# A change to a kernel

A Trainium2 kernel in Tile. Each change is traced through the code before it is run; then its result is given, and at the end why.

## The inputs

From the reference program:

~~~python
D_MODEL = 2048
BATCH = 1
SEQ = 512
DEPTH = 1
HEAD_DIM = 64
ATT_WIDTH = 1024
RWKV_WIDTH = 1024
MIX_WIDTH = ATT_WIDTH + RWKV_WIDTH
N_ATT_HEADS = ATT_WIDTH // HEAD_DIM
N_RWKV_HEADS = RWKV_WIDTH // HEAD_DIM
DIL_PATTERNS = ((128, 1), (512, 4), (2048, 16))
ATT_BLOCK = 128
ROPE_THETA = 10000.0
DECAY_LORA = 64
AAA_LORA = 64
GATE_LORA = 160
NORM_EPS = 1e-5
LNX_EPS = 64e-5
SHIFT_WIDTH = 3 * RWKV_WIDTH + DECAY_LORA + AAA_LORA + GATE_LORA
IN_WIDTH = 4 * ATT_WIDTH + SHIFT_WIDTH + RWKV_WIDTH
kernel_name = 'hymba_rwkv7_dilated_attention_hybrid'
_first_inputs = setup_inputs
_narrow_inputs = setup_inputs
~~~

The reference program's inputs, by name, type and shape:

~~~text
x: float32 [1, 512, 2048]
norm_g: float32 [1, 2048]
w_in: float32 [1, 2048, 8480]
shift_mu: float32 [1, 3360]
w0: float32 [1, 1024]
w2: float32 [1, 64, 1024]
a0: float32 [1, 1024]
a2: float32 [1, 64, 1024]
g2: float32 [1, 160, 1024]
k_k: float32 [1, 1024]
k_a: float32 [1, 1024]
r_k: float32 [1, 16, 64]
lnx_g: float32 [1, 1024]
lnx_b: float32 [1, 1024]
w_out: float32 [1, 2048, 2048]
final_g: float32 [2048]
~~~

## The kernel

This version passes the check below. Parts that the changes do not touch are left out, as marked.

~~~python
import math
from contextlib import ExitStack
import numpy as np
import concourse.bass as bass
import concourse.tile as tile
from concourse import mybir
from concourse.masks import make_identity
from concourse._compat import with_exitstack
F32 = mybir.dt.float32
F32R = mybir.dt.float32r
I32 = mybir.dt.int32
AF = mybir.ActivationFunctionType
ALU = mybir.AluOpType
AX = mybir.AxisListType
PSUM = bass.MemoryType.PSUM
DRAM = bass.MemoryType.DRAM
P = 128
T = 512
D = 2048
KT = D // P
NP = 8
C = 64
NCH = T // C
KAPPA = math.exp(-0.5)
EPS = 1e-5
LNX_EPS = 64e-5
VB = 352
PV = {}
# ... lines 29 to 33 left out
NPV = _o
class Model:
    def __init__(self):
        self.clock, self.ready, self.read = 0.0, {}, {}
    def after(self, outs, ins):
        t = 0.0
        for a in ins:
            t = max(t, self.ready.get(a.name, 0.0))
        for a in outs:
            t = max(t, self.ready.get(a.name, 0.0), self.read.get(a.name, 0.0))
        return t
    def done(self, t, outs, ins, latency):
        for a in ins:
            self.read[a.name] = max(self.read.get(a.name, 0.0), t)
        for a in outs:
            self.ready[a.name] = t + latency
class Engine:
    def __init__(self, model, eng, fixed, rate):
        self.model, self.eng, self.fixed, self.rate, self.busy = model, eng, fixed, rate, 0.0
    def cost(self, op, o, args):
        rate = self.rate
        if op == "reciprocal":
            rate = 0.0062
        elif op == "memset":
            return 0.04 + 0.0009 * math.prod(o.shape[1:])
        elif op in ("tensor_scalar", "tensor_copy") and self.fixed == 0.07:
            rate = 0.0006
        return self.fixed + rate * math.prod((args[0] if op == "tensor_reduce" else o).shape[1:])
    def __getattr__(self, op):
        fn = getattr(self.eng, op)
        def call(o, *args, **kw):
            m = self.model
            ins = [a for a in (*args, *kw.values()) if hasattr(a, "tensor")]
            start = max(self.busy, m.clock, m.after([o], ins))
            self.busy = start + self.cost(op, o, ins)
            m.done(self.busy, [o], ins, 0.12)
            return fn(o, *args, **kw)
        return call
    def when(self):
        return self.busy
class Tensor(Engine):
    def __init__(self, model, eng):
        super().__init__(model, eng, 0.0, 0.0)
        self.start = 0.0
    def __getattr__(self, op):
        fn = getattr(self.eng, op)
        def call(o, lhs, rhs, **kw):
            m = self.model
            rows = o.shape[0]
            load = rows * 0.00084
            passes = 2 if rhs.dtype != F32R and op == "matmul" else 1
            hold = math.prod(rhs.shape[1:]) * (1 if rhs.dtype == F32R else 2) / 2400
            if rows < P and o.offset >= 64 * 512:
                hold, passes = 0.02, 1
            w = max(m.after([], [lhs, rhs]), m.read.get(o.name, 0.0))
            for _ in range(passes):
                self.start = max(m.clock, self.start + load, w)
                m.clock = self.start + hold + 0.003
            m.done(m.clock, [o], [lhs, rhs], 0.2)
            return fn(o, lhs, rhs, **kw)
        return call
class Queue(Engine):
    def __init__(self, model, eng):
        super().__init__(model, eng, 0.47, 0.0)
    def dma_start(self, o, i):
        m = self.model
        self.busy = max(self.busy, m.clock, m.after([], [i]), m.read.get(o.name, 0.0)) + 0.47
        m.done(self.busy, [o], [i], 2.0 + math.prod(o.shape) / 90e3)
        return self.eng.dma_start(o, i)
@with_exitstack
def hymba_kernel(ctx: ExitStack, tc: tile.TileContext, xT, x, wa, wb, wo, pv, w2a2, g2, fg,
                 cst, rope, amask, bmask, out):
    nc = tc.nc
    ctx.enter_context(tc.manual_schedule())
    model = Model()
    V = Engine(model, nc.vector, 0.07, 0.00104)
    S = Engine(model, nc.scalar, 0.06, 0.00095)
    G = Engine(model, nc.gpsimd, 0.15, 0.0020)
    TE = Tensor(model, nc.tensor)
    Q = Queue(model, nc.sync)
    hp = ctx.enter_context(tc.tile_pool(name="hp", bufs=1))
    cp = ctx.enter_context(tc.tile_pool(name="cp", bufs=1))
    wp = ctx.enter_context(tc.tile_pool(name="wp", bufs=3))
    kp = ctx.enter_context(tc.tile_pool(name="kp", bufs=1))
    sp = ctx.enter_context(tc.tile_pool(name="sp", bufs=4))
    pm = ctx.enter_context(tc.tile_pool(name="pm", bufs=4, space=PSUM))
    pp = ctx.enter_context(tc.tile_pool(name="pp", bufs=4, space=PSUM))
    dp = ctx.enter_context(tc.tile_pool(name="dp", bufs=1, space=DRAM))
    K1N, K2N, K4N, RAWN, AHEAD = 6, 20, 9, 2, 2
    def k2(shape, name, dt=F32):
        return kp.tile(shape, dt, tag="k2", bufs=K2N, name=name)
    def k1(shape, name, dt=F32):
        return kp.tile(shape, dt, tag="k1", bufs=K1N, name=name)
    def k4(shape, name, dt=F32):
        return kp.tile(shape, dt, tag="k4", bufs=K4N, name=name)
    def ps(name, shape=(P, 512)):
        return pp.tile(list(shape), F32, tag="ps", name=name)
    def small(shape, name, bufs=12, dt=F32):
        return sp.tile(shape, dt, tag=f"s{shape[1]}", bufs=4 if shape[1] == 4 else bufs, name=name)
    pvt = cp.tile([P, NPV], F32, name="pvt")
    nc.scalar.dma_start(pvt, pv)
    def col(n, i):
        return pvt[:, PV[n] + i:PV[n] + i + 1]
    csts = cp.tile([P, 576], F32, name="csts")
    ident = csts[:, 0:128]
    qmask = csts[:, 128:192]
    fmask = csts[:, 192:320]
    gmask = [csts[:, 320:448], csts[:, 448:576]]
    bmt = cp.tile([P, 2 * P], F32, name="bmt")
    ones = k2([P, P], "ones")
    V.memset(ones, 1.0)
    bonesr = cp.tile([P, P], F32R, name="bonesr")
    hw0 = cp.tile([P, 16], F32, name="hw0")
    omu = cp.tile([P, 27], F32, name="omu")
    V.tensor_scalar(omu, pvt[:, 0:27], -1.0, 1.0, ALU.mult, ALU.add)
    warm = cp.tile([P, 1], F32, name="warm")
    S.activation(warm, ones[:, 0:1], AF.Tanh)
    hth, htl, normed = [], [], []
    rstd = cp.tile([P, T], F32, name="rstd")
    rtok = cp.tile([P, 4], F32, name="rtok")
    xt_b, xq_b, Lb = [], [], []
    def prologue():
        acc = k2([P, T], "acc")
        xs, sqs = [], []
        def load_x(k):
            xs.append(k2([P, T], f"xk{k}"))
            Q.dma_start(xs[k], xT[k])
        def square(k):
            if k == 0:
                sqs.append(xs[0])
                return
            sq = k2([P, T], f"xsq{k}")
            S.activation(sq, xs[k], AF.Square)
            G.tensor_tensor(acc, acc, sq, ALU.add)
        load_x(0)
        feed.load(0, 2)
        feed.load(1, 2)
        load_x(1)
        feed.load(0, 2)
        feed.load(1, 2)
        for k in range(KT):
            if k >= 2:
                load_x(k)
            if k in (6, 7):
                feed.load()
            hh = hp.tile([P, T], F32R, tag=f"hh{k}", name=f"hh{k}")
            hl = hp.tile([P, T], F32R, tag=f"hl{k}", name=f"hl{k}")
            S.activation(hh, xs[k], AF.Copy, scale=col("norm_g", k))
            V.scalar_tensor_tensor(hl, xs[k], col("norm_g", k), hh.bitcast(F32), ALU.mult, ALU.subtract)
            if k == 0:
                G.tensor_tensor(acc, xs[0], xs[0], ALU.mult)
            if k in (0, 2):
                feed.split(k // 2, 2, 0)
                feed.split(k // 2, 2, 1)
            if k >= 1:
                square(k)
            if k in (8, 9):
                feed.split(0)
                feed.split(1)
            hth.append(hh)
            htl.append(hl)
        Q.dma_start(csts, cst[:, 0:576])
        feed.load()
        feed.load()
        start(rms(acc), 0.916, acc)
        for i in range(2):
            xq_b.append(dp.tile([NCH, P, 32], F32, name=f"xq{i}"))
            xt_b.append(cp.tile([P, NCH, C], F32, name=f"xtf{i}"))
            Lb.append(cp.tile([P, NCH, P], F32, name=f"L{i}"))
        start(later(), 23.7)
    def later():
        bones = k2([P, P], "bones")
        Q.dma_start(bones, cst[:, 576:704])
        Q.dma_start(bmt, bmask)
        yield 1.59, bones
        V.tensor_copy(bonesr, bones)
        V.tensor_scalar(hw0, pvt[:, PV["w0"]:PV["w0"] + 16], 0.5, None, ALU.mult)
        for i in range(2):
            G.memset(xt_b[i], 0.0)
            G.tensor_copy(Lb[i][H[i], :, H[i]], ident[H[i], H[i]][:, None, :].to_broadcast([64, NCH, C]))
            yield 0.5, G
    def rms(acc):
        pr = ps("pr")
        for t in range(4):
            TE.matmul(pr[:, t:t + 1], acc[:, t * P:(t + 1) * P], ones[:, 0:1], start=True, stop=True)
        ms = small([P, 4], "ms")
        V.tensor_scalar(ms, pr[:, 0:4], 1.0 / D, EPS, ALU.mult, ALU.add)
        rs = yield from rsqrt(ms, "in")
        V.tensor_copy(rtok, rs)
        dg = k2([P, T], "dg")
        for t in range(4):
            V.tensor_scalar(dg[:, t * P:(t + 1) * P], ident, rtok[:, t:t + 1], None, ALU.mult)
        yield 1.266, dg
        prb = ps("prb")
        TE.matmul(prb, ones, dg, start=True, stop=True)
        V.tensor_copy(rstd, prb)
        normed.append(True)
    chunks = []
    extra = {3}
    class Feeder:
        def __init__(self):
            self.loaded = self.split_done = self.taken = 0
            self.raw, self.hl = {}, {}
        def load(self, i=None, nparts=1):
            part = 0
            if i is None:
                i = self.loaded
                if i >= len(chunks):
                    return
                self.loaded += 1
            elif i in self.raw:
                part = 1
            else:
                self.loaded += 1
            src, shape, name = chunks[i]
            n = shape[1] * shape[2]
            raw = self.raw.get(i) if part else wp.tile([P, 1024], F32, tag="raw", bufs=RAWN, name=f"raw{i}_{name}")
            dst = raw[:, :n].rearrange("p (a b) -> p a b", b=shape[2])
            w = shape[1] // nparts
            sl = slice(part * w, part * w + w)
            Q.dma_start(dst[:, sl, :], src[:, sl, :])
            self.raw[i] = raw
        def split(self, part, nparts=2, i=None):
            i = self.split_done if i is None else i
            if i >= len(chunks) or i not in self.raw:
                return
            src, shape, name = chunks[i]
            n = shape[1] * shape[2]
            if part == 0:
                if i in extra:
                    self.hl[i] = (k4([P, 1024], f"whi{i}", F32R), k4([P, 1024], f"wlo{i}", F32R))
                else:
                    self.hl[i] = (wp.tile([P, 1024], F32R, tag="whi", name=f"whi{i}"),
                                  wp.tile([P, 1024], F32R, tag="wlo", name=f"wlo{i}"))
            hi, lo = self.hl[i]
            sl = slice(part * n // nparts, (part + 1) * n // nparts)
            raw = self.raw[i]
            S.activation(hi[:, sl], raw[:, sl], AF.Copy)
            V.tensor_tensor(lo[:, sl], raw[:, sl], hi[:, sl].bitcast(F32), ALU.subtract)
            if part == nparts - 1:
                self.split_done += 1
                del self.raw[i]
        def get(self):
            i = self.taken
            self.taken += 1
            src, shape, name = chunks[i]
            n = shape[1] * shape[2]
            hi, lo = self.hl.pop(i)
            return (hi[:, :n].rearrange("p (a b) -> p a b", b=shape[2]),
                    lo[:, :n].rearrange("p (a b) -> p a b", b=shape[2]))
        def tick(self, j):
            if self.split_done < self.taken + AHEAD or self.split_done in extra:
                if j in (1, 3):
                    self.split(j // 2)
            if j == 4 and self.loaded < self.split_done + RAWN:
                self.load()
# ... lines 290 to 292 left out
    def wait_for(lat, *on):
        t = model.clock
        for x in on:
            t = max(t, x.when() if isinstance(x, Engine) else model.ready[x.name])
        return t + lat
    mark, credit, last, QUANT = [0.0], [0.0], [0.0], 0.18
    def pump():
        credit[0] = min(CAP, credit[0] + SHARE * (model.clock - mark[0]))
        mark[0] = model.clock
        if model.clock < last[0] + QUANT:
            return
        for s_ in sorted(sides, key=lambda s: (s[2], s[1])):
            while s_[1] <= model.clock and credit[0] > (-DEBT, 0, -99.0)[s_[2]]:
                t = model.clock
                try:
                    wait = next(s_[0])
# ... lines 309 to 311 left out
                finally:
                    credit[0] -= model.clock - t
                s_[1] = wait_for(*(wait if isinstance(wait, tuple) else (wait,)))
        if mark[0] != model.clock:
            last[0] = model.clock
        mark[0] = model.clock
    def first_evac(f, a):
        while not normed:
            yield 0.675
        f(a)
        yield 0.6
    def idle(us):
        model.clock += us
        pump()
    CAP, SHARE, DEBT = 0.8, 1.4, 2.4
    def start(gen, *wait, rank=1):
        sides.append([gen, wait_for(*(wait or (0.0,))), rank])
    def after(n, fn):
        deferred.append([n, fn])
    def step():
        for d_ in list(deferred):
            d_[0] -= 1
            if d_[0] <= 0:
                deferred.remove(d_)
                d_[1]()
        pump()
    items = []
    def add_a(nt, name, fn):
        for kc in range(2):
            chunks.append((wa[nt, :, kc * 8:kc * 8 + 8, :], (P, 8, P), name))
        items.append(("a", name, fn))
    def add_aa(nts, names, fns):
        for kc in range(2):
            for nt, name in zip(nts, names):
                chunks.append((wa[nt, :, kc * 8:kc * 8 + 8, :], (P, 8, P), name))
        items.append(("aa", names, fns))
    def add_v(b, fn):
        for kc in range(8):
            chunks.append((wb[b, :, kc * 2:kc * 2 + 2, :], (P, 2, VB), f"v{b}"))
        items.append(("v", b, fn))
    def add_o(nb, fn):
        for kc in range(8):
            chunks.append((wo[nb, :, kc * 2:kc * 2 + 2, :], (P, 2, 512), f"o{nb}"))
        items.append(("o", nb, fn))
    def add_half(nb, half, fn, last):
        for kc in range(4):
            if last:
                extra.add(len(chunks))
            chunks.append((wo[nb, :, kc * 4:kc * 4 + 4, half * 256:half * 256 + 256], (P, 4, 256), f"o{nb}{half}"))
        items.append(("t" if last else "h", nb, fn))
    def add_call(fn):
        items.append(("c", None, fn))
    def run_main():
        for kind, name, fn in items:
            if kind == "c":
                fn()
            elif kind == "a":
                acc_ps = pm.tile([P, T], F32, tag="mm", name=f"mm_{name}")
                for kc in range(2):
                    hi, lo = feed.get()
                    for kk in range(8):
                        k = kc * 8 + kk
                        TE.matmul(acc_ps, hi[:, kk, :], hth[k], start=(k == 0), stop=False)
                        step()
                        TE.matmul(acc_ps, hi[:, kk, :], htl[k], start=False, stop=False)
                        step()
                        TE.matmul(acc_ps, lo[:, kk, :], hth[k], start=False, stop=(k == KT - 1))
                        feed.tick(kk)
                        step()
                after(2, lambda f=fn, a=acc_ps: f(a))
            elif kind == "aa":
                accs = [pm.tile([P, T], F32, tag="mm", name=f"mm_{nm}") for nm in name]
                for kc in range(2):
                    hl = [feed.get() for _ in name]
                    for kk in range(8):
                        k = kc * 8 + kk
                        for i, (hi, lo) in enumerate(hl):
                            TE.matmul(accs[i], hi[:, kk, :], hth[k], start=(k == 0), stop=False)
                            step()
                            TE.matmul(accs[i], hi[:, kk, :], htl[k], start=False, stop=False)
                            step()
                            TE.matmul(accs[i], lo[:, kk, :], hth[k], start=False, stop=(k == KT - 1))
                            feed.tick((2 * kk + i) % 8)
                            step()
                for f, a in zip(fn, accs):
                    start(first_evac(f, a))
            elif kind == "h":
                accs = [pm.tile([P, 256], F32, tag="mm", name=f"mh{t}") for t in range(4)]
                for kc in range(4):
                    hi, lo = feed.get()
                    for kk in range(4):
                        k = kc * 4 + kk
                        for t in range(4):
                            tsl = slice(t * P, (t + 1) * P)
                            TE.matmul(accs[t], mh[k][:, tsl], hi[:, kk, :], start=(k == 0), stop=False)
                            TE.matmul(accs[t], mh[k][:, tsl], lo[:, kk, :], start=False, stop=False)
                            step()
                            TE.matmul(accs[t], ml[k][:, tsl], hi[:, kk, :], start=False, stop=(k == KT - 1))
                            feed.tick((kk * 4 + t) % 8)
                            step()
                after(2, lambda f=fn, a=accs: f(a))
            elif kind == "t":
                hl = [feed.get() for _ in range(4)]
                for t in range(4):
                    tsl = slice(t * P, (t + 1) * P)
                    a = pp.tile([P, 256], F32, tag="ps", name=f"mt{t}")
                    for k in range(KT):
                        hi, lo = (w[:, k % 4, :] for w in hl[k // 4])
                        TE.matmul(a, mh[k][:, tsl], hi, start=(k == 0), stop=False)
                        TE.matmul(a, mh[k][:, tsl], lo, start=False, stop=False)
                        TE.matmul(a, ml[k][:, tsl], hi, start=False, stop=(k == KT - 1))
                        step()
                    fn(t, a)
            else:
                n = VB if kind == "v" else 512
                while deferred and kind == "v":
                    deferred.pop(0)[1]()
                pool, tag = (pp, "ps") if kind == "o" and name % 2 else (pm, "mm")
                acc_ps = [pool.tile([P, 512], F32, tag=tag, name=f"m{kind}{name}{t}") for t in range(4)]
                hs_, ls_ = (hth, htl) if kind == "v" else (mh, ml)
                for kc in range(8):
                    hi, lo = feed.get()
                    for kk in range(2):
                        k = kc * 2 + kk
                        for t in range(4):
                            o = acc_ps[t][:, 0:n]
                            tsl = slice(t * P, (t + 1) * P)
                            TE.matmul(o, hs_[k][:, tsl], hi[:, kk, :], start=(k == 0), stop=False)
                            step()
                            TE.matmul(o, hs_[k][:, tsl], lo[:, kk, :], start=False, stop=False)
                            step()
                            TE.matmul(o, ls_[k][:, tsl], hi[:, kk, :], start=False, stop=(k == KT - 1))
                            feed.tick(kk * 4 + t)
                            step()
                after(2, lambda f=fn, a=acc_ps: f(a))
    def until(cond):
        while not cond():
            idle(0.2)
    def drain():
        while sides or deferred:
            step()
            idle(1.0)
    def shift_evac(src, mu, name, rows=P, scaled=True):
        u = k2([P, T + 1], f"u_{name}")
        G.memset(u[:rows, 0:1], 0.0)
        if scaled:
            V.tensor_tensor(u[:rows, 1:T + 1], src, rstd[:rows], ALU.mult)
        else:
            S.copy(u[:rows, 1:T + 1], src)
        d = k2([P, T], f"d_{name}")
        S.activation(d[:rows], u[:rows, 1:T + 1], AF.Copy, scale=omu[:rows, mu:mu + 1])
        V.scalar_tensor_tensor(d[:rows], u[:rows, 0:T], pvt[:rows, mu:mu + 1], d[:rows], ALU.mult, ALU.add)
        return d
    def flip_t(o, i, idn, row):
        if row == 0:
            TE.transpose(o, i, idn)
        else:
            TE.matmul(o, i, idn, start=True, stop=True)
    spill = {}
    def spill_out(key, t):
        d = dp.tile([P, T], F32, name=f"sp_{key}")
        Q.dma_start(d, t)
        spill[key] = d
    H = [slice(0, 64), slice(64, 128)]
    def evac(o, i, scale=None):
        if V.busy + 0.1 < S.busy:
            if scale is None:
                V.tensor_copy(o, i)
            else:
                V.tensor_scalar(o, i, scale, None, ALU.mult)
        elif scale is None:
            S.copy(o, i)
        else:
            S.activation(o, i, AF.Copy, scale=scale)
    state = {}
    scanned, solved, merged, built, half = set(), set(), set(), set(), {}
    def c3(t):
        return t.rearrange("p (c t) -> p c t", t=C)
    def hilo(src, name):
        hi = k2([P, T], f"h_{name}", F32R)
        lo = k2([P, T], f"l_{name}", F32R)
        S.activation(hi, src, AF.Copy)
        V.tensor_tensor(lo, src, hi.bitcast(F32), ALU.subtract)
        return hi, lo
    def blocks(dst, src, flip, name):
        z = k2([P, NCH, C], name)
        V.transpose(z.rearrange("p c t -> p (c t)"), src)
        yield 0.1, z
        for h in range(2):
            for i in range(2):
                for j in range(2):
                    if not flip and i == j:
                        continue
                    r = 64 * h + 32 * i
                    ro = 64 * (1 - h if flip else h) + 32 * j
                    evac(dst(h)[ro:ro + 32, :, 32 * i:32 * i + 32], z[r:r + 32, :, 32 * j:32 * j + 32])
                    yield 0.3
    wsp = {}
    def wprep(p):
        pc = slice(p * P, (p + 1) * P)
        wst = k1([P, 2, P], f"wst{p}")
        for h in range(2):
            Q.dma_start(wst[H[h]], w2a2[:, pc].rearrange("(j p) n -> p j n", j=2))
        yield 0.304, wst
        wsh = cp.tile([P, 2, P], F32R, tag="wsh", bufs=1, name=f"wsh{p}")
        wsl = cp.tile([P, 2, P], F32R, tag="wsl", bufs=1, name=f"wsl{p}")
        S.activation(wsh, wst, AF.Copy)
        yield 0.1, wsh
        V.tensor_tensor(wsl, wst, wsh.bitcast(F32), ALU.subtract)
        wsp[p] = (wsh, wsl)
    def pre(p, r, k, v):
        wsh, wsl = wsp.pop(p)
        kk = k2([P, T], f"kk{p}")
        S.activation(kk, k, AF.Copy, scale=col("k_k", p))
        sq = k2([P, T], f"sq{p}")
        S.activation(sq, kk, AF.Square)
        yield 0.0, sq
        zq = k2([P, T], f"zq{p}")
        V.transpose(zq, sq)
        rq, rt = (sp.tile([P, 32], F32, tag=n, bufs=1, name=f"{n}{p}") for n in ("rq", "rt"))
        G.memset(rq[:, 16:32], 0.0)
        V.tensor_reduce(rq[:, 0:16].rearrange("p (b c) -> p c b", b=2), zq.rearrange("p (c b s) -> p c b s", b=2, s=32), AX.X, ALU.add)
        V.transpose(rt, rq)
        yield 0.0, rt
        ssd = dp.tile([2, NCH, 2, 2, 32], F32, name=f"ssd{p}")
        for h in range(2):
            for i in range(2):
                for b in range(2):
                    r0 = 64 * h + 32 * i + 8 * b
                    Q.dma_start(ssd[i, :, h, b], rt[r0:r0 + 8])
        ssb = sp.tile([P, 2, 32], F32, tag="ssb", bufs=2, name=f"ssb{p}")
        for g in range(4):
            Q.dma_start(ssb[32 * g:32 * g + 32], ssd.rearrange("i c h b t -> (c h b) i t"))
        yield 0.0
        pw = ps(f"pw{p}")
        TE.matmul(pw, wsh[:, 0, :], tws[0], start=True, stop=False)
        TE.matmul(pw, wsl[:, 0, :], tws[0], start=False, stop=True)
        sw = k2([P, T], f"sw{p}")
        S.activation(sw, pw, AF.Tanh, bias=hw0[:, p:p + 1], scale=0.5)
        S.activation(sw, sw, AF.Copy, scale=0.5, bias=0.5)
        yield 1.0
        pa = ps(f"pa{p}")
        TE.matmul(pa, wsh[:, 1, :], tws[1], start=True, stop=False)
        TE.matmul(pa, wsl[:, 1, :], tws[1], start=False, stop=True)
        a = k2([P, T], f"a{p}")
        S.activation(a, pa, AF.Tanh, bias=hw0[:, 8 + p:9 + p], scale=0.5)
        S.activation(a, a, AF.Copy, scale=0.5, bias=0.5)
        cum = k2([P, T], f"cum{p}")
        for j in range(2):
            V.tensor_tensor_scan(cum[:, j * 256:j * 256 + 256], bmt, sw[:, j * 256:j * 256 + 256], 0.0, ALU.mult, ALU.add)
        yield 0.2, cum
        W = k2([P, NCH, C + 1], f"W{p}")
        G.memset(W[:, :, 0:1], 1.0)
        S.activation(W[:, :, 1:C + 1], c3(cum), AF.Exp, scale=-KAPPA)
        wi = k2([P, NCH, C], f"wi{p}")
        S.activation(wi, c3(cum), AF.Exp, scale=KAPPA)
        yield 0.1, W
        bt = k2([P, T], f"bt{p}")
# ... lines 570 to 572 left out
        V.tensor_tensor(c3(bt), c3(bt), wi, ALU.mult)
        wc = small([P, NCH], f"wc{p}")
        V.tensor_copy(wc[:, :, None], W[:, :, C:C + 1])
        yield 0.1, bt
# ... lines 577 to 590 left out
        md = dp.tile([NCH, P, 32], F32, name=f"md{p}")
        Q.dma_start(md.rearrange("c p t -> p c t"), mc)
        while p >= 1 and p - 1 not in solved:
            yield 0.5
        Mp = k4([P, 32, 32], f"Mp{p}")
# ... lines 596 to 598 left out
        rn2 = sp.tile([P, 32], F32, tag="rn2", bufs=2, name=f"rn2_{p}")
        V.tensor_tensor(rn2, ssb[:, 0, :], ssb[:, 1, :], ALU.add)
        V.tensor_scalar(rn2, rn2, 1e-24, None, ALU.max)
        V.reciprocal(rn2, rn2)
        start(subst(p, Mp, rn2), 0.06, Mp, rn2, rank=-1)
        V.tensor_scalar(a, a, -1.0, col("k_a", p), ALU.add, ALU.mult)
        V.scalar_tensor_tensor(k, a, 1.0, k, ALU.add, ALU.mult)
        rk = k2([P, T], f"rk{p}")
        V.scalar_tensor_tensor(rk, r, col("r_k", p), k, ALU.mult, ALU.mult)
# ... lines 608 to 616 left out
        spill_out(f"bn{p}", bn)
        while p >= 1 and p - 1 not in built:
            yield 0.5
        L = Lb
        X = [k4([P, NCH, P], f"X{h}_{p}") for h in range(2)]
# ... lines 622 to 626 left out
        FT = k4([P, NCH, P], f"FT{p}")
# ... lines 628 to 643 left out
        yield 0.2
        yield from blocks(lambda h: X[h][:, :, H[h]], bt, True, f"zb{p}")
        A = [k2([P, NCH, C], f"A{h}_{p}") for h in range(2)]
        yield from blocks(lambda h: A[h], v, True, f"zv{p}")
        for h in range(2):
            G.memset(A[h][H[h], 0, :], 0.0)
        state[p] = dict(X=X, L=L, FT=FT, A=A, xt=xt_b[p % 2], wc=wc)
        yield 0.5
    def subst(p, Mp, rn2):
        while p >= 1 and p - 1 not in solved:
            yield 0.287
        V.tensor_tensor(Mp, Mp, rn2[:, None, :].to_broadcast([P, 32, 32]), ALU.mult)
        XT = sp.tile([P, 8, 32], F32, tag="XT", bufs=1, name=f"XT{p}")
        tmp = sp.tile([P, 8, 32], F32, tag="Xtmp", bufs=1, name=f"Xtmp{p}")
# ... lines 658 to 662 left out
        for j in range(31):
            n = 31 - j
            G.tensor_tensor(tmp[:, :, j + 1:32], XT[:, :, j:j + 1].to_broadcast([P, 8, n]),
                            Mp[:, j, j + 1:32][:, None, :].to_broadcast([P, 8, n]), ALU.mult)
            G.tensor_tensor(XT[:, :, j + 1:32], XT[:, :, j + 1:32], tmp[:, :, j + 1:32], ALU.add)
            yield -1.5, G
        solved.add(p)
        xq = xq_b[p % 2]
        for g in range(4):
            Q.dma_start(xq.rearrange("c (q g s) t -> g (c q) s t", q=4, g=4)[g], XT[32 * g:32 * g + 32])
        start(merges(p), rank=0)
        start(build(p), rank=0)
        start(scan(p), rank=0)
    def merges(p):
        while p >= 2 and p - 2 not in scanned:
            yield 2.16
        mo, xt, xqv = half.pop(p), xt_b[p % 2], xq_b[p % 2].rearrange("c p t -> p c t")
# ... lines 680 to 683 left out
        yield 0.531, xd
        def merge(lhs, xs, tag, blocks):
            xn = k1([P, NCH, 32], f"xn{tag}{p}")
            V.transpose(xn.rearrange("p c t -> p (c t)"), xs.rearrange("p c t -> p (c t)"))
            yield 0.1, xn
            zp = ps(f"zp{tag}{p}", (P, 2, NCH, 32))
# ... lines 690 to 707 left out
        while p not in state or p not in merged:
            yield 0.5
        st = state[p]
        X, L, FT, xt = (st[n] for n in ("X", "L", "FT", "xt"))
# ... lines 712 to 727 left out
    def scan(p):
        while p not in built or (p >= 1 and p - 1 not in scanned):
# ... lines 730 to 733 left out
        for c in range(NCH):
            if c % 4 == 0:
                Y = ps(f"Y{p}{c}", (P, 2, 4, C))
# ... lines 737 to 772 left out
    def rsqrt(vv, name):
        n = vv.shape[1]
        t = small([P, n], f"rt_{name}")
        y = small([P, n], f"ry_{name}")
        V.tensor_scalar(t.bitcast(I32), vv.bitcast(I32), 1, None, ALU.logical_shift_right)
        V.tensor_scalar(y.bitcast(I32), t.bitcast(I32), -1.0, float(0x5F3759DF), ALU.mult, ALU.add)
        for _ in range(3):
            V.scalar_tensor_tensor(t, y, -0.5, y, ALU.mult, ALU.mult)
            V.tensor_tensor(t, t, vv, ALU.mult)
            V.scalar_tensor_tensor(y, t, 1.5, y, ALU.add, ALU.mult)
            yield 0.0, y
        return y
    rp, am = [], []
    def att_consts():
        for i in range(2):
            c_ = Lb[0].rearrange("p c t -> p (c t)")[:, i * T:(i + 1) * T]
            Q.dma_start(c_, rope[i])
            G.tensor_tensor(c_, c_, rstd, ALU.mult)
            rp.append(c_)
        for i, (o_, n_) in enumerate(((0, 384), (384, 384), (768, 512))):
            m_ = (Lb[1].rearrange("p c t -> p (c t)")[:, 0:T], Lb[1].rearrange("p c t -> p (c t)")[:, T:2 * T], xt_b[0].rearrange("p c t -> p (c t)"))[i]
            Q.dma_start(m_[:, 0:n_], amask[:, o_:o_ + n_])
            am.append(m_)
    def att_mask(t):
        return (am[0][:, 0:128], am[0][:, 128:384], am[1][:, 0:384], am[2])[t]
    vt = []
    glt = {}
    def v_alloc():
        for t in range(4):
            vt.append(k4([P, 1024], f"vt{t}"))
    def v_evac(b, acc_ps):
        n = VB if b < 2 else VB - 32
        for t in range(4):
# ... lines 806 to 815 left out
    def sig(dst, src):
        S.activation(dst, src, AF.Tanh, scale=0.5)
        V.tensor_scalar(dst, dst, 0.5, 0.5, ALU.mult, ALU.add)
# ... lines 819 to 848 left out
    def assemble(g, j, rot):
# ... lines 850 to 861 left out
        for pr_ in range(2):
# ... lines 863 to 871 left out
            else:
                for h in range(2):
                    raw_ = raws[2 * pr_ + h]
                    kd = k2([P, T], f"kd_{g}{pr_}{h}", F32R)
                    klo = k2([P, T], f"kl_{g}{pr_}{h}", F32R)
                    S.activation(kd, raw_, AF.Copy)
                    V.tensor_tensor(klo, raw_, kd.bitcast(F32), ALU.subtract)
                    tl_["k", h] = kd
# ... lines 880 to 883 left out
    def two(pa, t):
        o = 256 if t == 3 else 0
        return pa[:, o:o + 768].rearrange("p (j c) -> p j c", j=2)[:, :, t * P - o:t * P - o + P]
    def att(g):
        units = [(2 * g + pr_, t) for pr_ in range(2) for t in range(4)]
        po, ssb_, pts = {}, {}, {}
        for u in range(len(units) + 2):
            if u < len(units):
# ... lines 892 to 896 left out
                for h in range(2):
# ... lines 898 to 900 left out
                    ss = k2([P, T], f"ss{pair}{h}{t}")
                    nm = small([P, 1], f"nm{pair}{h}{t}")
                    V.tensor_tensor_reduce(ss[:, 0:nv], sc[:, 0:nv], att_mask(t), -0.125, 3.0e38,
                                           ALU.add, ALU.min, accum_out=nm)
                    den = small([P, 1], f"den{pair}{h}{t}")
                    S.activation(ss[:, 0:nv], ss[:, 0:nv], AF.Exp, bias=nm, scale=-1.0, accum_out=den)
                    ssb_[u, h] = (ss, den)
            if u >= 2:
                pair, t = units[u - 2]
                if t == 3:
                    po[pair] = pm.tile([P, T], F32, tag="mm", name=f"po{pair}")
# ... lines 912 to 918 left out
                if t == 3:
                    if f"s{pair}" in spill:
                        o = yl.pop(pair)
                        V.tensor_tensor(o, o, po.pop(pair), ALU.mult)
                    else:
                        o = k2([P, T], f"o{pair}")
                        S.copy(o, po.pop(pair))
                    spill_out(f"o{pair}", o)
                elif t == 2 and f"s{pair}" in spill:
                    fetch_y(pair, f"s{pair}")
            if 1 <= u <= len(units):
                pair, t = units[u - 1]
                for h in range(2):
# ... lines 932 to 938 left out
                    if t == 0:
                        S.copy(pa[:, 0:P], pt[:, 0:P])
                    else:
                        S.copy(two(pa, t),
                               pt[:, 0:2 * P].rearrange("p (j c) -> p j c", j=2))
# ... lines 944 to 953 left out
    def gl128_evac(p_):
        d = shift_evac(p_, PV["mu_gl"], "gl128")
        sig(d, d)
        glt[0] = cp.tile([P, T], F32R, tag="ph", bufs=2, name="g128h")
        glt[1] = cp.tile([P, T], F32R, tag="ph", bufs=2, name="g128l")
        S.activation(glt[0], d, AF.Copy)
        V.tensor_tensor(glt[1], d, glt[0].bitcast(F32), ALU.subtract)
    mix = [None] * 16
    gated = set()
    yl = {}
    def fetch_y(idx, key):
        y = k2([P, T], f"yl{idx}")
        Q.dma_start(y, spill[key])
        yl[idx] = y
    def gate_g(p):
# ... lines 969 to 973 left out
        gh = cp.tile([P, 2, P], F32R, tag="wsh", bufs=1, name=f"gh{p}")
        gl = cp.tile([P, 2, P], F32R, tag="wsl", bufs=1, name=f"gl{p}")
        fetch_y(8 + p, f"y{p}")
        yield 1.56, gw, yl[8 + p]
        S.activation(gh, gw, AF.Copy)
        V.tensor_tensor(gl[:, 0, :], gw[:, 0, :], gh[:, 0, :].bitcast(F32), ALU.subtract)
        S.activation(gl[0:64, 1, :], gw[0:64, 1, :], AF.Copy)
        V.tensor_tensor(gl[64:128, 1, :], gw[64:128, 1, :], gh[64:128, 1, :].bitcast(F32), ALU.subtract)
        yield 1.611, gl
# ... lines 983 to 987 left out
        V.tensor_tensor(yl[8 + p], yl[8 + p], pg, ALU.mult)
        gated.add(8 + p)
        yield 0.0
    def gate(idx, z_ps):
        until(lambda: idx < 8 or idx in gated)
        y = yl.pop(idx, None)
        z = k2([P, T], f"zz{idx}")
        V.tensor_tensor(z, z_ps, rstd, ALU.mult)
        th = k2([P, T], f"zt{idx}")
        S.activation(th, z, AF.Tanh, scale=0.5)
        V.scalar_tensor_tensor(th, th, 1.0, z, ALU.add, ALU.mult)
        if y is None:
            V.tensor_scalar(th, th, 0.5, None, ALU.mult)
# ... lines 1001 to 1004 left out
    KO = list(range(8, 16)) + list(range(8))
    mh, ml = [], []
    def mix_split():
        for i, f in enumerate(KO):
            while mix[f] is None:
                yield 4.614
            h_ = hp.tile([P, T], F32R, tag=f"hh{i}", name=f"mh{f}")
            l_ = hp.tile([P, T], F32R, tag=f"hl{i}", name=f"ml{f}")
            S.activation(h_, mix[f], AF.Copy)
            V.tensor_tensor(l_, mix[f], h_.bitcast(F32), ALU.subtract)
            mh.append(h_)
            ml.append(l_)
            yield 1.05
    fgt = []
    ssq = cp.tile([P, 4, 5], F32, name="ssq")
    yt = {}
    def residual(nb):
        for t in range(4):
            yt[t, nb] = k2([P, 512], f"y{nb}{t}")
            Q.dma_start(yt[t, nb], x[t * P:(t + 1) * P, nb * 512:(nb + 1) * 512])
    def out_add(t, nb, sl, i, a):
        y = yt[t, nb][:, sl]
        V.tensor_tensor(y, y, a, ALU.add)
        S.activation(a, y, AF.Square, accum_out=ssq[:, t, i:i + 1])
        if i < 4:
            G.tensor_tensor(y, y, fgt[nb][:, sl], ALU.mult)
    def out_evac(nb, accs):
        for t in range(4):
            out_add(t, nb, slice(0, 512), nb, accs[t])
    def half_evac(accs):
        for t in range(4):
            out_add(t, 3, slice(0, 256), 3, accs[t])
    def last_evac(t, a):
        out_add(t, 3, slice(256, 512), 4, a)
        rs_ = small([P, 1], f"rs{t}")
        V.tensor_reduce(rs_, ssq[:, t, :], AX.X, ALU.add)
        V.tensor_scalar(rs_, rs_, 1.0 / D, EPS, ALU.mult, ALU.add)
        S.activation(rs_, rs_, AF.Sqrt)
        V.reciprocal(rs_, rs_)
        row = out[t * P:(t + 1) * P]
        for nb in (0, 2, 1):
            y = yt[t, nb]
            if nb == 2:
                S.activation(y, y, AF.Copy, scale=rs_)
            else:
                V.tensor_scalar(y, y, rs_, None, ALU.mult)
            Q.dma_start(row[:, nb * 512:(nb + 1) * 512], y)
        y = yt[t, 3]
        S.activation(y[:, 0:256], y[:, 0:256], AF.Copy, scale=rs_)
        V.scalar_tensor_tensor(y[:, 256:512], y[:, 256:512], rs_, fgt[3][:, 256:512], ALU.mult, ALU.mult)
        Q.dma_start(row[:, 1536:2048], y)
    rkv = {}
    tlh = {}
    tws = []
    def lora_evac(p_):
        t_ = shift_evac(p_, PV["mu"] + 24, "lora")
        S.activation(t_[0:64], t_[0:64], AF.Tanh)
        start(lora_stack(t_), 0.0, t_)
    def stack(dst, src, los):
        S.activation(dst, src, AF.Copy)
        for r in los:
            V.tensor_tensor(dst[r], src[r], dst[r].bitcast(F32), ALU.subtract)
    def lora_stack(t_):
        dup = [k2([P, T], f"dup{j}") for j in range(2)]
        for j in range(2):
            for h in range(2):
                Q.dma_start(dup[j][H[h]], t_[H[j]])
        yield 0.06, dup[0], dup[1]
        for j in range(2):
            tw = cp.tile([P, T], F32R, tag="ph", bufs=2, name=f"tws{j}")
            stack(tw, dup[j], (H[1],))
            tws.append(tw)
    def rkv_evac(p, which, mi, p_):
        rkv[p, which] = shift_evac(p_, PV["mu"] + mi, f"{which}{p}")
        if which == "v":
            r, k, v = (rkv.pop((p, n)) for n in "rkv")
            start(pre(p, r, k, v), 0.0, v)
    add_aa((0, 9), ("lora", "k0"), (lora_evac, lambda a: rkv_evac(0, "k", 8, a)))
    NZ, EARLY = 7, {2: 1, 3: 1, 4: 1, 5: 1, 6: 1}
    zs = iter(range(NZ))
    def add_z(n):
        for _ in range(n):
            p = next(zs, None)
            if p is not None:
                add_a(42 + p, f"z{p}", lambda a, p=p: gate(p, a))
    for p in range(NP):
        add_z(EARLY.get(p, 0))
        add_call(lambda p=p: until(lambda: p < 3 or p - 3 in scanned))
        if p:
            add_a(1 + 8 + p, f"k{p}", lambda a, p=p: rkv_evac(p, "k", 8 + p, a))
        add_a(1 + p, f"r{p}", lambda a, p=p: rkv_evac(p, "r", p, a))
        add_call(lambda p=p: start(wprep(p)))
        add_a(1 + 16 + p, f"v{p}", lambda a, p=p: rkv_evac(p, "v", 16 + p, a))
    add_z(NZ)
    add_a(41, "gl128", gl128_evac)
    add_call(lambda: until(lambda: NP - 1 in half))
    add_call(v_alloc)
    for b in range(3):
        add_v(b, lambda a, b=b: v_evac(b, a))
        if b == 0:
            add_call(lambda: until(lambda: 6 in scanned))
    add_call(lambda: until(lambda: NP - 1 in built))
    add_call(att_consts)
    for g in range(4):
        for i in range(4):
            add_a(25 + 4 * g + i, f"qk{g}{i}", lambda a, g=g, i=i: rope_evac(g, i, a))
    for p in range(NP):
        add_call(lambda p=p: start(gate_g(p), 0.21))
        add_a(50 + p, f"z{8 + p}", lambda a, p=p: gate(8 + p, a))
    for p in range(NZ, NP):
        add_call(lambda p=p: fetch_y(p, f"o{p}"))
        if p == NP - 1:
            add_call(lambda: pre_mix())
        add_a(42 + p, f"z{p}", lambda a, p=p: gate(p, a))
    def pre_mix():
        drain()
        for p in range(NZ):
            fetch_y(p, f"o{p}")
            mix[p] = yl.pop(p)
        start(mix_split(), 4.875)
    def pre_out():
        drain()
        for nb in range(4):
            f_ = k2([P, 512], f"fg{nb}")
            Q.dma_start(f_, fg[nb * 512:(nb + 1) * 512][None, :].to_broadcast([P, 512]))
            fgt.append(f_)
        residual(0)
    add_call(pre_out)
    for nb in range(3):
        add_o(nb, lambda a, nb=nb: out_evac(nb, a))
        add_call(lambda nb=nb: residual(nb + 1))
    add_half(3, 0, half_evac, False)
    add_half(3, 1, last_evac, True)
# ... lines 1138 to 1140 left out
def _consts():
# ... lines 1142 to 1156 left out
    rope = np.stack([np.tile(np.cos(ang).T, (4, 1)), np.tile(np.sin(ang).T, (4, 1))]).astype(np.float32)
# ... lines 1158 to 1169 left out
def _layout(inp):
    f = {k: np.asarray(v) for k, v in inp.items()}
    A = 1024
# ... lines 1173 to 1193 left out
    cols = np.concatenate(cols)
    wa = w[:, cols].reshape(KT, P, nt, P).transpose(2, 1, 0, 3)
    vcols = np.concatenate([2 * A + np.arange(A), lo0 + 256 + np.arange(32)])
    wb = w[:, vcols].reshape(KT, P, 3, VB).transpose(2, 1, 0, 3)
    wo = f["w_out"][0].reshape(KT, P, 4, 512)
    wo = wo[list(range(8, 16)) + list(range(8))].transpose(2, 1, 0, 3)
    mu = f["shift_mu"][0]
    pv = np.zeros((P, NPV), np.float32)
    def put(n, i, v):
        pv[:len(v), PV[n] + i] = v
# ... lines 1204 to 1222 left out
def kernel(**inputs):
# ... lines 1224 to 1228 left out
    for name, a in arrs.items():
        arrays[f"in_{name}_dram"] = a
        args.append(nc.dram_tensor(f"in_{name}_dram", a.shape, mybir.dt.from_np(a.dtype), kind="ExternalInput").ap())
    args.append(nc.dram_tensor("out_0_dram", (T, D), F32, kind="ExternalOutput").ap())
# ... lines 1233 to 1237 left out
~~~

## The check

Each version is built for the chip and then run in the instruction-level simulator with its race detector on. The run must end, and the outputs must be finite and agree with the reference within bounds. A version can fail by a data race, a semaphore race, a deadlock, NaN or inf, wrong values, a read of memory that it has not written, or a refusal by the build. The simulator fills memory that was never written with NaN and refuses most reads of bytes that still belong to an earlier tile. Tile gives a tile its slot at its first write; tiles of one tag take their slots in the order in which the code first writes them, while other ready work may be reordered; a deadlock over slots is found when the kernel is built. The race detector takes semaphore waits and drains, with what follows from them, as order. Queue order serves between TensorE's matmuls and transposes, except in the row-tile case below; on another engine it does not order a compute instruction's write after an earlier compute instruction's read, whatever the distance. It also counts as data races, when nothing orders them, two engines on one PSUM bank and 32-partition quadrant, reads included; two matmuls from different row tiles of one tiling mode into one bank and quadrant; and two Pool instructions in which different Q7 cores both read or both write the same 16 partitions, the cores being counted from each operand's start partition. A wait on an engine's compute instruction covers its earlier compute instructions. Most reads of SBUF or PSUM bytes last written under another tensor's name are refused, padding included.

## Change 1, to the kernel above

~~~diff
--- before.py
+++ after.py
@@ -111,6 +111,7 @@
     G = Engine(model, nc.gpsimd, 0.15, 0.0020)
     TE = Tensor(model, nc.tensor)
     Q = Queue(model, nc.sync)
+    SQ = Queue(model, nc.scalar)
     hp = ctx.enter_context(tc.tile_pool(name="hp", bufs=1))
     cp = ctx.enter_context(tc.tile_pool(name="cp", bufs=1))
     wp = ctx.enter_context(tc.tile_pool(name="wp", bufs=3))
@@ -154,17 +155,21 @@
     xt_b, xq_b, Lb = [], [], []
     def prologue():
         acc = k2([P, T], "acc")
-        xs, sqs = [], []
+        xs = []
         def load_x(k):
             xs.append(k2([P, T], f"xk{k}"))
             Q.dma_start(xs[k], xT[k])
-        def square(k):
-            if k == 0:
-                sqs.append(xs[0])
-                return
-            sq = k2([P, T], f"xsq{k}")
-            S.activation(sq, xs[k], AF.Square)
-            G.tensor_tensor(acc, acc, sq, ALU.add)
+        def squares():
+            for k in range(KT):
+                S.activation(xs[k], xs[k], AF.Square)
+                if k == 1:
+                    V.tensor_tensor(acc, xs[0], xs[1], ALU.add)
+                elif k:
+                    V.tensor_tensor(acc, acc, xs[k], ALU.add)
+                if k % 2:
+                    yield 0.0, S
+            yield 0.0, acc
+            yield from rms(acc)
         load_x(0)
         feed.load(0, 2)
         feed.load(1, 2)
@@ -180,13 +185,9 @@
             hl = hp.tile([P, T], F32R, tag=f"hl{k}", name=f"hl{k}")
             S.activation(hh, xs[k], AF.Copy, scale=col("norm_g", k))
             V.scalar_tensor_tensor(hl, xs[k], col("norm_g", k), hh.bitcast(F32), ALU.mult, ALU.subtract)
-            if k == 0:
-                G.tensor_tensor(acc, xs[0], xs[0], ALU.mult)
             if k in (0, 2):
                 feed.split(k // 2, 2, 0)
                 feed.split(k // 2, 2, 1)
-            if k >= 1:
-                square(k)
             if k in (8, 9):
                 feed.split(0)
                 feed.split(1)
@@ -195,7 +196,7 @@
         Q.dma_start(csts, cst[:, 0:576])
         feed.load()
         feed.load()
-        start(rms(acc), 0.916, acc)
+        start(squares(), 0.0, rank=-1)
         for i in range(2):
             xq_b.append(dp.tile([NCH, P, 32], F32, name=f"xq{i}"))
             xt_b.append(cp.tile([P, NCH, C], F32, name=f"xtf{i}"))
@@ -520,6 +521,8 @@
         V.tensor_tensor(wsl, wst, wsh.bitcast(F32), ALU.subtract)
         wsp[p] = (wsh, wsl)
     def pre(p, r, k, v):
+        while p not in wsp:
+            yield 0.3
         wsh, wsl = wsp.pop(p)
         kk = k2([P, T], f"kk{p}")
         S.activation(kk, k, AF.Copy, scale=col("k_k", p))
@@ -1035,24 +1038,26 @@
         for t in range(4):
             out_add(t, 3, slice(0, 256), 3, accs[t])
     def last_evac(t, a):
+        pre_ = small([P, 1], f"sum{t}")
+        V.tensor_reduce(pre_, ssq[:, t, 0:4], AX.X, ALU.add)
+        V.tensor_scalar(pre_, pre_, 1.0 / D, EPS, ALU.mult, ALU.add)
         out_add(t, 3, slice(256, 512), 4, a)
         rs_ = small([P, 1], f"rs{t}")
-        V.tensor_reduce(rs_, ssq[:, t, :], AX.X, ALU.add)
-        V.tensor_scalar(rs_, rs_, 1.0 / D, EPS, ALU.mult, ALU.add)
-        S.activation(rs_, rs_, AF.Sqrt)
+        S.activation(rs_, ssq[:, t, 4:5], AF.Sqrt, bias=pre_, scale=1.0 / D)
         V.reciprocal(rs_, rs_)
         row = out[t * P:(t + 1) * P]
+        two_ = SQ if t == 3 else Q
+        y = yt[t, 3]
+        V.scalar_tensor_tensor(y[:, 256:512], y[:, 256:512], rs_, fgt[3][:, 256:512], ALU.mult, ALU.mult)
+        S.activation(y[:, 0:256], y[:, 0:256], AF.Copy, scale=rs_)
+        two_.dma_start(row[:, 1536:2048], y)
         for nb in (0, 2, 1):
             y = yt[t, nb]
             if nb == 2:
                 S.activation(y, y, AF.Copy, scale=rs_)
             else:
                 V.tensor_scalar(y, y, rs_, None, ALU.mult)
-            Q.dma_start(row[:, nb * 512:(nb + 1) * 512], y)
-        y = yt[t, 3]
-        S.activation(y[:, 0:256], y[:, 0:256], AF.Copy, scale=rs_)
-        V.scalar_tensor_tensor(y[:, 256:512], y[:, 256:512], rs_, fgt[3][:, 256:512], ALU.mult, ALU.mult)
-        Q.dma_start(row[:, 1536:2048], y)
+            (two_ if nb == 2 else Q).dma_start(row[:, nb * 512:(nb + 1) * 512], y)
     rkv = {}
     tlh = {}
     tws = []
~~~

### Trace

1. Hunks in order.
- `SQ = Queue(model, nc.scalar)`: a second DMA queue on ScalarE; no buffer.
- `square(k)` and `sqs` go; generator `squares()` squares `xs[k]` in place on ScalarE, sums into `acc` on VectorE, then runs `rms(acc)`. Tag `k2`, 16 `xsq`-type tiles fewer by 15.
- `G.tensor_tensor(acc, xs[0], xs[0], ...)` and the `square(k)` call leave the prologue loop.
- `start(rms(acc), 0.916, acc)` becomes `start(squares(), 0.0, rank=-1)`.
- `pre` gains `while p not in wsp: yield 0.3`.
- `last_evac`: new `pre_` in tag `s1`; `Sqrt` takes `bias=pre_`; the `yt[t, 3]` store moves first; two stores use `SQ` at t = 3.

2. In-place squares. Can `xs[k]` be squared before `hh` and `hl` read it? `S.activation(hh, xs[k], ...)` and `V.scalar_tensor_tensor(hl, xs[k], ...)` are issued for k = 0..15 inside the loop, and `start(squares(), ...)` comes after it. The square is a write after two reads of the same tile, which Tile tracks and orders with waits. No value of `hh` or `hl` changes.

3. The sum. k = 0: square only. k = 1: `acc = xs[0] + xs[1]`, the first write of `acc`, over all 128 × 512 elements. k = 2..15 add one tile each; k = 8 adds `xs[8]`, k = 15 adds the last. All 16 squares enter once, matching `1.0 / D` with D = 16 × 128. Operands are full fp32 SBUF tiles starting at partition 0, legal on both engines.

4. Emission of `squares`. `wait` is `(0.0,)`, so `wait_for(0.0)` returns the clock. With rank −1, `(-DEBT, 0, -99.0)[-1]` is −99, so credit never blocks it, and it sorts first. `yield 0.0, acc` comes after k = 15, when `model.ready` holds the name. `yield 0.0, S` paces the pairs on ScalarE's modelled busy time: 0.06 + 0.00095 × 512 = 0.55 µs a square, about 8.7 µs for 16, followed by `rms`.

5. Tag `k2` count, 20 slots. Do the longer lifetimes overflow? First writes in order: `ones` (1), `xk0..xk15` (17), `acc` at k = 1 (18). `xk0` and `xk1` end at the k = 1 add and `xk`k at its own add. `bones` (19) and `dg` (20) follow in either order. The 21st tile, `u_lora` in `shift_evac`, is written only after `normed` is set, because `first_evac` holds on `while not normed`. By then every reader of `ones`, `acc` and all `xk` is already issued, so any slot it needs belongs to a tile whose readers precede it in every queue. No slot cycle forms here.

6. Later `normed`. Does any evacuation read `rstd` before `V.tensor_copy(rstd, prb)`? The `aa` item is guarded by `first_evac`. The next item, `r0`, is not: `after(2, ...)` calls `rkv_evac`, which reads `rstd` in `shift_evac`. Model time decides. A fp32r matmul has `load` = 128 × 0.00084 = 0.108 and `hold` = 512/2400 = 0.213, so each advances the clock by 0.108 + 0.213 + 0.003 = 0.324 µs. The `aa` item has 96 matmuls (31 µs) and `r0` has 48 (15.5 µs), so the `r0` evacuation is issued about 46 µs after the prologue ends. The prologue has no matmul, so the clock is 0 there; `Q` has about 27 DMAs at 0.47 µs plus latency 2 + 65536/90e3 = 2.7 µs, so ScalarE finishes its prologue work near 16 to 20 µs. Squares end near 26 to 30 µs; `rms` adds three `rsqrt` rounds and `yield 1.266, dg`, about 5 µs. `normed` is set near 35 µs, some 10 µs ahead of the unguarded read.

7. `ident` in `rms`: `Q.dma_start(csts, cst[:, 0:576])` is still issued before `start(squares(), ...)`, so `csts` is written first.

8. PSUM. `pr` and `prb` use tag `ps` in `pp`, separate from the `mm` accumulators in `pm`; matmuls from `rms` interleaved with an open group land in other banks, so their `start=True` clears no foreign bits. `pm` has 4 slots: `mm_lora`, `mm_k0`, `mm_r0`, `mm_v0`. `first_evac` polls every 0.675 µs, so both `aa` evacuations are issued near 36 µs, before `r0` ends and well before a fifth tile is needed near 62 µs.

9. Order into `pre(0, ...)`. `rkv.pop((0, "k"))` occurs at the `v0` evacuation near 62 µs, after step 8's evacuation of `k0`. `tws[0]` is filled by `lora_stack`, started at about 36 µs, a few DMA latencies earlier than that. The new `while p not in wsp` loop ends once `wprep(p)` finishes, and `wprep(p)` is started before `v{p}` for every p; it only adds a guard.

10. `last_evac` arithmetic. `ssq[:, t, 0:3]` is written by `out_evac` for nb = 0..2 and column 3 by `half_evac`. Is column 3 written before the new early reduce? `half_evac` is deferred by `after(2, ...)`; the `t` item calls `step()` 16 times for t = 0 before `fn(t, a)`, so it has been issued for all four t. `pre_` = (s0+s1+s2+s3)/D + EPS. The Trainium skill, ScalarE: Activation LUTs, gives `func(scale * in + bias)` with a per-partition bias allowed, so `rs_` = sqrt(s4/D + `pre_`), the old quantity. `ssq[:, t, 4:5]` is written by `out_add(..., 4, a)` two lines earlier on the same engine, a read after write that Tile guards with a wait. The shapes are [128, 1] fp32.

11. Tag `s1`: `small([P, 1])` has 12 slots; `last_evac` now takes 2 tiles for each t, 8 in all, each dead after its own t.

12. Stores. For `yt[t, 3]`: columns 0:256 were multiplied by `fgt[3]` in `half_evac` (i = 3 < 4) and get `rs_` here; columns 256:512 get `rs_` and `fgt[3]` together. The two writes are disjoint SBUF columns on two engines, and the DMA reads both after them. Destinations 1536:2048, 0:512, 1024:1536, 512:1024 cover each row block once. `nc.scalar.dma_start` is a plain fp32 copy; the Trainium skill, DMA: Bandwidth & Descriptors, lists ACT as an HWDGE issuer. At t = 3 the two queues write disjoint DRAM columns.

13. Removed GpSimd work carried waits only on `acc` and `xsq`; the VectorE adds carry equivalent ones. Parts of `pump` and the call of `prologue` are left out, so the times in step 6 are estimates from the printed model. The shifted timing also alters later interleaving in left-out generators, which cannot be checked.

14. Weighing. No printed line yields a certain fault. The riskiest new access is the unguarded read of `rstd` at the `r0` evacuation, closed by a margin of about 10 µs of model time, with `while not normed` closing the earlier two. Next is the `k2` count, which reaches 20 of 20 at most and is closed by that same line. The version is expected to pass.

Verdict before the run: it passes the check (chance of passing: 80 in 100).

### Result

The version read memory that it had not written, or went out of bounds.

~~~text
RuntimeError: Attempt to read data for sbuf tensor rstd_92 (id: 14) accessed memory that's uninitialized
~~~

## Trying a fix

The message says that `rstd_92` is read before any write. Only `V.tensor_copy(rstd, prb)` in `rms` writes `rstd`; `first_evac` guards `lora` and `k0`, but `r0` reaches `shift_evac` unguarded. Step 6 added `load` to every matmul. In `Tensor`, `load` counts from the previous `start`, so `start + load` (0.108) hides behind the clock (0.216). Thus 96 + 48 matmuls take about 31 µs plus waits, not 46, while step 6 puts `normed` near 35. `start(squares(), 0.0, rank=-1)` set this off by moving the squares behind the prologue. A repair must supply an order, not a margin. Holding `v0` until `k0` is evacuated lets `r0`'s deferred evacuation, which runs inside `v0`, follow `normed`; it also protects `rkv.pop`. `pre`'s reads of `tws` rest on time alone too.

~~~diff
--- before.py
+++ after.py
@@ -522,5 +522,5 @@
         wsp[p] = (wsh, wsl)
     def pre(p, r, k, v):
-        while p not in wsp:
+        while p not in wsp or len(tws) < 2:
             yield 0.3
         wsh, wsl = wsp.pop(p)
@@ -1100,4 +1100,6 @@
         add_a(1 + p, f"r{p}", lambda a, p=p: rkv_evac(p, "r", p, a))
         add_call(lambda p=p: start(wprep(p)))
+        if p == 0:
+            add_call(lambda: until(lambda: (0, "k") in rkv))
         add_a(1 + 16 + p, f"v{p}", lambda a, p=p: rkv_evac(p, "v", 16 + p, a))
     add_z(NZ)
~~~

`until` calls `idle`, which pumps `squares` and both `first_evac` generators but never runs `deferred`, so the `r0` evacuation is issued only after `rstd` is written and `k0` evacuated. `pre` then waits for both `tws` tiles. No tile is added. The risks are a changed order of first writes in the `k2` tag, with its 20 slots, and a second fault in the left-out generators or in `last_evac`. The slot order seems safe, since the readers of the early tiles are already issued. Chance of passing: 80 in 100.

The patched version passed the check.

The run confirms that the order now holds in the simulator (the patched version was not run on a chip), but tests neither hunk alone. The patch cures the fault but adds order: `v0` also waits for `k0`, and `pre` for `tws`, whose need no run showed. It gives up issuing `v0` matmuls during that hold. `until(lambda: normed)` at the same place would suffice for `rstd`. That `r0` was the reader is inferred from printed lines.

## Why change 1 failed

The deciding rule is issue order: instructions are traced when Python reaches them, so a read traced before the tile's first write has no writer to wait on. Before the change, only timing protected the read: `acc` was summed inside the prologue and `rms` could start 0.916 after it was ready. On a chip (not run), the projection would be scaled by whatever those SBUF bytes held.

The trace in hindsight. Step 6 found the unguarded read but closed it with a sum where the code takes a `max`: "each advances the clock by 0.108 + 0.213 + 0.003 = 0.324 µs". Operand stalls add time to the corrected count, but on the step's own estimates the margin of 10 µs was gone. The step also omitted the VectorE adds (15 at 0.60 µs, 9.0 µs, partly beside the squares) and the `feed.split` work on both engines.

The error carried on. On those estimates step 8's "before `r0` ends" fails, and the 62 µs of steps 8 and 9 is about 42 µs unstalled (192 matmuls). Step 5's claim that the 21st `k2` tile follows `normed` overlooked that `r0`'s `shift_evac` can come first. Step 1 should read 15 `xsq` tiles fewer. Step 13's waits "only on `acc` and `xsq`" left out `xs[0]`, which the removed k = 0 product read. Step 14 rests on the margin of step 6 and the slot claim of step 5, so it falls with them.

To carry over. When a change delays a producer in a kernel whose issue order follows a modelled clock, list every reader of its tile and check that each is issued after the write, by its place in the code or by a flag such as `normed`. Where only a time margin protects a read, recompute it from the model's own lines, telling `max` from a sum.
